# A change to a kernel

A Trainium2 kernel in Tile for eight cores. Each change is traced through the code before it is run; then its result is given, and at the end why.

## The reference

~~~python
import jax, jax.numpy as jnp
from jax import lax
import numpy as np
D_MODEL = 1024
BATCH = 1
SEQ = 1024
DEPTH = 1
PLE_DIM = 256
HG_HEADS = 4
HG_DK = 128
HG_DV = 128
HG_KW = HG_HEADS * HG_DK
HG_VW = HG_HEADS * HG_DV
HG_CHUNK = 64
FOX_HEADS = 8
FOX_DH = 64
FOX_W = FOX_HEADS * FOX_DH
FOX_BLOCK = 128
D_FF = ((-(-8 * D_MODEL // 3) + 255) // 256) * 256
EPS = 1e-6
OFF_HG_Q = 0
OFF_HG_F = OFF_HG_Q + HG_KW
OFF_HG_I = OFF_HG_F + HG_KW
OFF_HG_G = OFF_HG_I + HG_VW
OFF_FOX_Q = OFF_HG_G + HG_VW
OFF_FOX_K = OFF_FOX_Q + FOX_W
OFF_FOX_V = OFF_FOX_K + FOX_W
OFF_FOX_F = OFF_FOX_V + FOX_W
OFF_GATE = OFF_FOX_F + FOX_HEADS
IN_COLS = OFF_GATE + 2 * D_MODEL
kernel_name = "hgrn2_fox_gated_hybrid"
def rms_norm(x, g):
    xf = x.astype(jnp.float32)
    y = xf * lax.rsqrt(jnp.mean(xf * xf, axis=-1, keepdims=True) + EPS)
    return (y * g.astype(jnp.float32)).astype(x.dtype)
def hgrn2_mixer(q, f_logit, i, g, lb, o_gain):
    B, S, _ = q.shape
    f32 = jnp.float32
    qf = jax.nn.silu(q.astype(f32))
    fg = lb + (1.0 - lb) * jax.nn.sigmoid(f_logit.astype(f32))
    kf = 1.0 - fg
    logf = jnp.log(fg)
    vf = i.astype(f32)
    n = S // HG_CHUNK
    def to_chunks(t, d):
        return t.reshape(B, n, HG_CHUNK, HG_HEADS, d).transpose(1, 0, 3, 2, 4)
    qc = to_chunks(qf, HG_DK)
    kc = to_chunks(kf, HG_DK)
    vc = to_chunks(vf, HG_DV)
    bc = jnp.cumsum(to_chunks(logf, HG_DK), axis=3)
    causal = jnp.tril(jnp.ones((HG_CHUNK, HG_CHUNK), dtype=bool))[:, :, None]
    def step(state, xs):
        qt, kt, vt, bt = xs
        inter = jnp.einsum('bhtc,bhcv->bhtv', qt * jnp.exp(bt), state)
        diff = bt[:, :, :, None, :] - bt[:, :, None, :, :]
        decay = jnp.exp(jnp.where(causal, diff, -jnp.inf))
        scores = jnp.einsum('bhtc,bhsc,bhtsc->bhts', qt, kt, decay)
        intra = jnp.einsum('bhts,bhsv->bhtv', scores, vt)
        b_last = bt[:, :, -1:, :]
        new_state = (jnp.exp(b_last[:, :, 0, :])[..., None] * state
                     + jnp.einsum('bhsc,bhsv->bhcv', kt * jnp.exp(b_last - bt), vt))
        return new_state, inter + intra
    s0 = jnp.zeros((B, HG_HEADS, HG_DK, HG_DV), f32)
    _, o = lax.scan(step, s0, (qc, kc, vc, bc))
    o = o.transpose(1, 0, 3, 2, 4).reshape(B, S, HG_HEADS, HG_DV)
    o = rms_norm(o, o_gain).reshape(B, S, HG_VW)
    o = o * jax.nn.silu(g.astype(f32))
    return o.astype(q.dtype)
def forgetting_attention(q, k, v, f_logit, f_bias, q_gain, k_gain):
    B, S, _ = q.shape
    f32 = jnp.float32
    def heads(t):
        return t.reshape(B, S, FOX_HEADS, FOX_DH).transpose(0, 2, 1, 3)
    qh = rms_norm(heads(q), q_gain).astype(f32)
    kh = rms_norm(heads(k), k_gain).astype(f32)
    vh = heads(v)
    logf = jax.nn.log_sigmoid(f_logit.astype(f32) + f_bias.astype(f32))
    c = jnp.cumsum(logf, axis=1).transpose(0, 2, 1)
    scale = FOX_DH ** -0.5
    outs = []
    for blk in range(S // FOX_BLOCK):
        t0 = blk * FOX_BLOCK
        t1 = t0 + FOX_BLOCK
        s = jnp.einsum('bhtd,bhsd->bhts', qh[:, :, t0:t1], kh[:, :, :t1]) * scale
        s = s + c[:, :, t0:t1, None] - c[:, :, None, :t1]
        mask = (t0 + jnp.arange(FOX_BLOCK))[:, None] >= jnp.arange(t1)[None, :]
        s = jnp.where(mask, s, -jnp.inf)
        pr = jax.nn.softmax(s, axis=-1).astype(vh.dtype)
        outs.append(jnp.einsum('bhts,bhsd->bhtd', pr, vh[:, :, :t1]))
    o = jnp.concatenate(outs, axis=2)
    return o.transpose(0, 2, 1, 3).reshape(B, S, FOX_W)
def setup_float32(seed: int = 0) -> dict:
    key = jax.random.key(0)
    ks = jax.random.split(key, 24)
    f32 = jnp.float32
    def w(k, shape, fan_in):
        return jax.random.normal(k, shape, f32) * (fan_in ** -0.5)
    def gain(k, shape):
        return 1.0 + 0.02 * jax.random.normal(k, shape, f32)
    return {
        "x": jax.random.normal(ks[0], (BATCH, SEQ, D_MODEL), f32),
        "p": jax.random.normal(ks[1], (DEPTH, BATCH, SEQ, PLE_DIM), f32),
        "norm_mix_g": gain(ks[2], (DEPTH, D_MODEL)),
        "w_in": w(ks[3], (DEPTH, D_MODEL, IN_COLS), D_MODEL),
        "hg_lb_logits": 0.1 * jax.random.normal(ks[4], (DEPTH + 1, HG_KW), f32),
        "hg_onorm_g": gain(ks[5], (DEPTH, HG_DV)),
        "fox_f_bias": jax.random.uniform(ks[6], (DEPTH, FOX_HEADS), f32, minval=1.0, maxval=4.0),
        "fox_q_norm_g": gain(ks[7], (DEPTH, FOX_DH)),
        "fox_k_norm_g": gain(ks[8], (DEPTH, FOX_DH)),
        "w_branch_a": w(ks[9], (DEPTH, HG_VW, D_MODEL), HG_VW),
        "w_branch_b": w(ks[10], (DEPTH, FOX_W, D_MODEL), FOX_W),
        "w_out": w(ks[11], (DEPTH, D_MODEL, D_MODEL), D_MODEL),
        "norm_ffn_g": gain(ks[12], (DEPTH, D_MODEL)),
        "w_ffn_gate": w(ks[13], (DEPTH, D_MODEL, D_FF), D_MODEL),
        "w_ffn_up": w(ks[14], (DEPTH, D_MODEL, D_FF), D_MODEL),
        "w_ffn_down": w(ks[15], (DEPTH, D_FF, D_MODEL), D_FF),
        "norm_ple_g": gain(ks[16], (DEPTH, D_MODEL)),
        "w_ple_gate": w(ks[17], (DEPTH, D_MODEL, D_MODEL), D_MODEL),
        "w_ple_proj": w(ks[18], (DEPTH, PLE_DIM, D_MODEL), PLE_DIM),
    }
def reference_float32(x, p, norm_mix_g, w_in, hg_lb_logits, hg_onorm_g, fox_f_bias, fox_q_norm_g,
              fox_k_norm_g, w_branch_a, w_branch_b, w_out, norm_ffn_g, w_ffn_gate, w_ffn_up,
              w_ffn_down, norm_ple_g, w_ple_gate, w_ple_proj):
    lower_bounds = jnp.cumsum(jax.nn.softmax(hg_lb_logits.astype(jnp.float32), axis=0), axis=0)
    for layer in range(DEPTH):
        h = rms_norm(x, norm_mix_g[layer])
        z = h @ w_in[layer]
        y_a = hgrn2_mixer(z[..., OFF_HG_Q:OFF_HG_F], z[..., OFF_HG_F:OFF_HG_I],
                          z[..., OFF_HG_I:OFF_HG_G], z[..., OFF_HG_G:OFF_FOX_Q],
                          lower_bounds[layer], hg_onorm_g[layer])
        y_b = forgetting_attention(z[..., OFF_FOX_Q:OFF_FOX_K], z[..., OFF_FOX_K:OFF_FOX_V],
                                   z[..., OFF_FOX_V:OFF_FOX_F], z[..., OFF_FOX_F:OFF_GATE],
                                   fox_f_bias[layer], fox_q_norm_g[layer], fox_k_norm_g[layer])
        gate_a = jax.nn.sigmoid(z[..., OFF_GATE:OFF_GATE + D_MODEL])
        gate_b = jax.nn.sigmoid(z[..., OFF_GATE + D_MODEL:IN_COLS])
        merged = gate_a * (y_a @ w_branch_a[layer]) + gate_b * (y_b @ w_branch_b[layer])
        x = x + merged @ w_out[layer]
        hf = rms_norm(x, norm_ffn_g[layer])
        x = x + (jax.nn.silu(hf @ w_ffn_gate[layer]) * (hf @ w_ffn_up[layer])) @ w_ffn_down[layer]
        hp = rms_norm(x, norm_ple_g[layer])
        x = x + jax.nn.sigmoid(hp @ w_ple_gate[layer]) * (p[layer] @ w_ple_proj[layer])
    return x
_drawn_inputs = setup_float32
def setup_float32(seed=0):
    import zlib
    import numpy as np
    out = dict(_drawn_inputs(seed))
    spreads = {}
    factors = {'norm_mix_g': 5.052,
     'hg_lb_logits': 8.0,
     'hg_onorm_g': 7.57,
     'fox_q_norm_g': 8.0,
     'fox_k_norm_g': 8.0,
     'norm_ffn_g': 14.751,
     'norm_ple_g': 200.0,
     'w_ple_gate': 22.848,
     'p': 8.0,
     'w_ple_proj': 8.0}
    for name, (base, spread) in spreads.items():
        noise = np.random.default_rng([zlib.crc32(name.encode()), seed]).standard_normal(out[name].shape)
        drawn = base * np.exp(spread * noise) if base else spread * noise
        out[name] = __import__('jax').numpy.asarray(drawn.astype(out[name].dtype))
    for name, factor in factors.items():
        out[name] = (out[name] * factor).astype(out[name].dtype)
    return out
def setup_inputs():
    return {k: jnp.asarray(v).astype(jnp.bfloat16) for k, v in setup_float32(0).items()}
def reference(**inputs):
    out = reference_float32(**{k: v.astype(jnp.float32) for k, v in inputs.items()})
    return jax.tree.map(lambda v: v.astype(jnp.bfloat16), out)
~~~

## The kernel

This version passes the check below. Parts that the changes do not touch are left out, as marked.

~~~python
import numpy as np
import ml_dtypes
import concourse.bass as bass
import concourse.tile as tile
from concourse import mybir
from concourse.replica_groups import PhysicalAddress, get_dma_mask_from_physical, logical_to_physical_core_id
BF = mybir.dt.bfloat16
FH = mybir.dt.float16
F32 = mybir.dt.float32
U8 = mybir.dt.uint8
AF = mybir.ActivationFunctionType
ALU = mybir.AluOpType
AX = mybir.AxisListType
EPS = 1e-6
def input_shard_spec():
    return {}
def _tables():
    i = np.arange(128)
    s, t = i[:, None], i[None, :]
    neg = -1e30
    idn = np.eye(128, dtype=np.float32)
    mask_n = np.where(t > s, neg, 0.0)
# ... lines 23 to 32 left out
def kernel(tc, ins, outs):
    nc = tc.nc
    V, S, P, T = nc.vector, nc.scalar, nc.gpsimd, nc.tensor
# ... lines 36 to 40 left out
    D = bass.ds
# ... lines 42 to 46 left out
    with st:
        const = st.enter_context(tc.tile_pool(name="const", bufs=1))
        ring = st.enter_context(tc.tile_pool(name="ring", bufs=10))
        ps = st.enter_context(tc.tile_pool(name="ps", bufs=1, space=bass.MemoryType.PSUM))
        mix = ExitStack()
        mx = mix.enter_context(tc.tile_pool(name="mix", bufs=1, side="right"))
        early = ExitStack()
        ea = early.enter_context(tc.tile_pool(name="early", bufs=1))
        def psm():
            return ps.tile([128, 512], F32, name="m", tag="m", bufs=5)
        def pst(dt=FH):
            return ps.tile([128, 8, 128], dt, name="t", tag="t", bufs=2)
        bfc = const.tile([128, 384], BF, name="bfc")
        fhc = const.tile([128, 128], FH, name="fhc")
        f32c = const.tile([128, 256], F32, name="f32c")
        u8c = const.tile([128, 256], U8, name="u8c")
        halfc = const.tile([128, 1], F32, name="halfc")
        gainr = const.tile([26, 128], BF, name="gainr")
        gain = const.tile([128, 26], F32, name="gain")
        xo = const.tile([128, 1024], BF, name="xo")
        po = const.tile([128, 256], BF, name="po")
        fqg = const.tile([128, 64], BF, name="fqg")
        fkg = const.tile([128, 64], BF, name="fkg")
        gg = const.tile([128, 64], F32, name="gg")
        fb = const.tile([128, 1], BF, name="fb")
        ong = const.tile([128, 128], BF, name="ong")
        idb, idh = bfc[:, 0:128], fhc[:, :]
        nhalf = const.tile([128, 8], F32, name="nhalf")
        zc = const.tile([128, 1], F32, name="zc")
        V.memset(nhalf[:], -0.5)
        V.memset(zc[:], 0.0)
        epsc = const.tile([128, 1], F32, name="epsc")
        V.memset(epsc[:], EPS)
        wraw = ea.tile([128, 8, 706], BF, name="wraw")
        wv = w_in.rearrange("(k p) c -> p k c", p=128)
        V.memset(wraw[:, :, 321:322], 0.0)
        xs = [ea.tile([128, 1024], BF, name="xt", tag="xt", bufs=8) for _ in range(8)]
        def load_x(i):
            base = (half if i < 4 else oth) * 512 + (i % 4) * 128
            nc.sync.dma_start(out=xs[i][:], in_=x[D(base, 128), :])
        def load_w(eng, o, src, n):
            eng.dma_start(out=wraw[:, :, o : o + n], in_=wv[:, :, D(src, n)])
        sp = nc.sync
        S.dma_start(out=bfc[:], in_=bfc_d[:, :])
        load_x(0)
        S.dma_start(out=gainr[0:8, :], in_=ins["norm_mix_g"][0].rearrange("(k p) -> k p", p=128))
        S.dma_start(out=gainr[24:26, :], in_=ins["hg_lb_logits"][:, D(head * 128, 128)])
# ... lines 94 to 114 left out
        pay_a = const.tile([128, 8, 128], FH, name="pay_a")
        pay_b = const.tile([128, 8, 64], FH, name="pay_b")
        rcv_a = const.tile([128, 8, 128], FH, name="rcv_a")
        rcv_b = const.tile([128, 8, 64], FH, name="rcv_b")
        sga = const.tile([128, 2048], FH, name="sga")
        pp = const.tile([128, 1024], FH, name="pp")
        hg = const.tile([128, 8, 128], FH, name="hg")
        P.memset(pay_a[:], 0.0)
        def wtile(pieces, pool=None, after=None):
            t = (pool or ring).tile([128, 8, 512], BF, name="w", tag="w")
            if after is not None:
                P.tensor_copy(t[0:1, 0, 0:512:256], after)
            for dst, src in pieces(t):
                nc.sync.dma_start(out=dst, in_=src)
            return t
        kp = lambda ap: ap.rearrange("(k p) c -> p k c", p=128)
        def w_gu(n, pool=None, after=None):
            return wtile(lambda t: [(t[:, :, 0:256], kp(ins["w_ffn_gate"][0][:, n * 256 : n * 256 + 256])), (t[:, :, 256:512], kp(ins["w_ffn_up"][0][:, n * 256 : n * 256 + 256]))], pool, after)
        def w_dn(n, pool=None, after=None):
            m = 4 if n < 5 else 2
            return wtile(lambda t: [(t[:].rearrange("p (k a) c -> p k (a c)", a=2)[:, 0:m, :], kp(ins["w_ffn_down"][0][n * 512 : n * 512 + m * 128, :]))], pool, after)
        def w_gate(n):
            return wtile(lambda t: [(t[:], kp(w_in[:, 3592 + n * 512 : 4104 + n * 512]))])
# ... lines 138 to 147 left out
        wgu, wdn = {}, {}
        wgu[0] = w_gu(0)
        V.tensor_copy(fhc[:], bfc[:, 0:128])
        wsc = mx.tile([128, 8, 706], FH, name="wsc")
        def scale_w(a, b, ks=range(8), act=()):
            for k in ks:
                if k in act:
                    S.activation(wsc[:, k, a:b], wraw[:, k, a:b], AF.Copy, scale=gain[:, k : k + 1])
                else:
                    V.tensor_scalar(wsc[:, k, a:b], wraw[:, k, a:b], gain[:, k : k + 1], None, ALU.mult)
        hT = mx.tile([128, 8, 1024], FH, name="hT")
        qx = mx.tile([128, 8, 64], FH, name="qx")
        kx = mx.tile([128, 8, 64], FH, name="kx")
        vv = mx.tile([128, 8, 192], FH, name="vv")
        vf = mx.tile([128, 8, 65], FH, name="vf")
        gs = mx.tile([128, 4, 128], FH, name="gs")
        lgl = mx.tile([128, 8], F32, name="lgl")
        qT = mx.tile([67, 1024], FH, name="qT")
        kT = mx.tile([67, 1024], FH, name="kT")
        ss = mx.tile([128, 8], F32, name="ss")
        rs = mx.tile([128, 8], F32, name="rs")
        rq = mx.tile([128, 8, 2], F32, name="rq")
        def stat(i):
            S.activation(pp[:], xs[i][:], AF.Square, scale=1.0 / 32, accum_out=ss[:, i : i + 1])
            P.tensor_scalar(rs[:, i : i + 1], ss[:, i : i + 1], EPS, None, ALU.add)
            P.tensor_tensor(out=rs[:, i : i + 1], in0=rs[:, i : i + 1], in1=nhalf[:, 0:1], op=ALU.pow)
        def norm_x(i):
            xn = ea.tile([128, 1024], FH, name="xn", tag="xn", bufs=3)
            V.tensor_scalar(xn[:], xs[i][:], rs[:, i : i + 1], None, ALU.mult)
            return xn
        def norm_t(xn):
            tp = pst()
            for k in range(8):
                T.transpose(tp[:, k, :], xn[:, k * 128 : (k + 1) * 128], idh)
            return tp
        def norm_e(i, tp, evac):
            evac(hT[:, :, i * 128 : (i + 1) * 128], tp[:])
        def proj_mm(i, pa=None, a=0, b=321):
            pa = pa or psm()
            for k in range(8):
                T.matmul(pa[:, a:b], hT[:, k, i * 128 : (i + 1) * 128], wsc[:, k, a:b], start=(k == 0), stop=(k == 7))
            return pa
        def proj_sq(i, pa):
            for h in range(2):
                j2 = mx.tile([128, 64], FH, name="j2", tag="j2", bufs=2)
                S.activation(j2[:], pa[:, h * 64 : h * 64 + 64], AF.Square, scale=0.125, accum_out=rq[:, i, h : h + 1])
        def proj_rq(i):
            S.activation(rq[:, i, :], rq[:, i, :], AF.Ln, bias=epsc[:])
            S.activation(rq[:, i, :], rq[:, i, :], AF.Exp, scale=-0.5)
        def proj_v(i, pa):
            S.copy(vv[:, i, :], pa[:, 128:320])
        def proj_lgl(i, pa):
            V.tensor_scalar(lgl[:, i : i + 1], pa[:, 320:321], fb[:], None, ALU.add)
        def proj_qk(i, pa):
            if i < 6:
                proj_lgl(i, pa)
            V.scalar_tensor_tensor(qx[:, i, :], pa[:, 0:64], rq[:, i, 0:1], gg[:], ALU.mult, ALU.mult)
            V.tensor_scalar(kx[:, i, :], pa[:, 64:128], rq[:, i, 1:2], None, ALU.mult)
        def proj_rq_pool(i):
            P.tensor_scalar(rq[:, i, :], rq[:, i, :], EPS, None, ALU.add)
            P.tensor_tensor(out=rq[:, i, :], in0=rq[:, i, :], in1=nhalf[:, 0:2], op=ALU.pow)
        def proj_gs_a(i, pa):
            S.activation(gs[:, i, :], pa[:, 322:450], AF.Sigmoid)
        def proj_gs_m(i, pa):
            V.tensor_tensor(out=gs[:, i, :], in0=gs[:, i, :], in1=pa[:, 322:450], op=ALU.mult)
        kx3 = mx.tile([128, 8, 3], FH, name="kx3")
        lg = mx.tile([128, 8], F32, name="lg")
        la = mx.tile([128, 8], F32, name="la")
        le = mx.tile([128, 8], F32, name="le")
        ncs = mx.tile([128, 8], F32, name="ncs")
        P.memset(kx3[:, :, 0:1], 1.0)
        P.memset(le[:, 0:1], 0.0)
        def c_in():
            V.tensor_copy(lg[:, D(half * 4, 4)], lgl[:, 0:4])
            V.tensor_copy(lg[:, D(oth * 4, 4)], lgl[:, 4:8])
            V.tensor_scalar(la[:], lg[:], -1.0, None, ALU.mult)
            V.tensor_tensor(out=la[:], in0=la[:], in1=lg[:], op=ALU.max)
            V.tensor_scalar(lg[:], lg[:], 0.0, None, ALU.min)
        def c_ls():
            S.activation(la[:], la[:], AF.Exp, scale=-1.0)
            S.activation(la[:], la[:], AF.Ln, bias=1.0)
            V.tensor_tensor(out=lg[:], in0=lg[:], in1=la[:], op=ALU.subtract)
            V.tensor_tensor_scan(le[:, 1:8], lg[:, 0:7], zc[:].to_broadcast([128, 7]), 0.0, ALU.add, ALU.add)
        def c_sum():
            pc = psm()
            T.matmul(pc[:, 0:8], f32c[:, 0:128], lg[:], start=True, stop=False)
            T.matmul(pc[:, 0:8], f32c[:, 128:256], le[:], start=False, stop=True)
            V.tensor_scalar(ncs[:], pc[:, 0:8], -1.0, None, ALU.mult)
            V.tensor_copy(kx3[:, :, 1], ncs[:])
            V.tensor_tensor(out=kx3[:, :, 2], in0=ncs[:], in1=kx3[:, :, 1], op=ALU.subtract)
        def fox_t(lh):
            o = half if lh == 0 else oth
            tp = pst()
            for i in range(4):
                T.transpose(tp[0:64, i, :], qx[:, lh * 4 + i, :], idh)
                T.transpose(tp[0:64, 4 + i, :], kx[:, lh * 4 + i, :], idh)
            V.tensor_copy(qT[0:64, D(o * 512, 512)].rearrange("p (i t) -> p i t", i=4), tp[0:64, 0:4, :])
            V.tensor_copy(kT[0:64, D(o * 512, 512)].rearrange("p (i t) -> p i t", i=4), tp[0:64, 4:8, :])
            P.tensor_copy(vf[:, D(o * 4, 4), 0:64], vv[:, lh * 4 : lh * 4 + 4, 0:64])
        lb = const.tile([128, 2], F32, name="lb")
        ldif = const.tile([128, 1], F32, name="ldif")
        noml = const.tile([128, 1], F32, name="noml")
        Bo = mx.tile([128, 513], F32, name="Bo")
        B2 = mx.tile([128, 513], F32, name="B2")
        ko = mx.tile([128, 512], FH, name="ko")
        ke = mx.tile([128, 512], FH, name="ke")
        sg = mx.tile([128, 512], F32, name="sg")
        sq = mx.tile([128, 512], FH, name="sq")
        qs = mx.tile([128, 512], FH, name="qs")
        qe = mx.tile([128, 512], FH, name="qe")
        qh = sq
        k2 = mx.tile([128, 512], FH, name="k2")
        dec = mx.tile([128, 4], F32, name="dec")
        kn = mx.tile([128, 4, 128], FH, name="kn")
        kn2 = mx.tile([128, 3, 128], FH, name="kn2")
        Ss = [mx.tile([128, 128], F32, name="S%d" % j) for j in range(3)]
        Sb = [mx.tile([128, 128], BF, name="Sb%d" % j) for j in range(4)]
        X = {w: mx.tile([128, 512], FH, name="X%d" % w) for w in (64, 32, 16, 8)}
        qd = mx.tile([128, 512], BF, name="qd")
        kd = mx.tile([128, 512], BF, name="kd")
        zt = mx.tile([128, 128], FH, name="zt")
# ... lines 269 to 273 left out
        def dtile():
            return mx.tile([128, 512], F32, name="d", tag="d", bufs=5)
        def win(ap, w):
            return ap.rearrange("p (n w) -> p n w", w=w)
        Bt = Bo[:, 1:513]
        def diff(eng, w, first):
            d = dtile()
            eng.tensor_tensor(out=win(d[:], w), in0=win(Bt, w), in1=Bo[:, first:513:w].unsqueeze(2).to_broadcast([128, 512 // w, w]) if first else Bo[:, 0:512:w].unsqueeze(2).to_broadcast([128, 512 // w, w]), op=ALU.subtract)
            return d
        def H_in(a):
            pz = psm()
            for k in range(8):
                T.matmul(pz[:], wsc[:, k, a : a + 128], hT[:, k, 0:512], start=(k == 0), stop=(k == 7))
            return pz
        def H_scan():
            S.preload_act_table_set("natural_log_exp_and_others")
            S.activation(Bo[:, 1:513], sg[:], AF.Ln, scale=lb[:, 1:2], bias=lb[:, 0:1])
            V.tensor_tensor_scan(Bo[:, 1:513], Bo[:, 1:513], zc[:].to_broadcast([128, 512]), 0.0, ALU.add, ALU.add)
        def H_inter_q():
            d = diff(P, 128, 0)
            S.activation(qe[:], d[:], AF.Exp)
        def H_inter_k():
            d = diff(P, 128, 128)
            S.activation(k2[:, 0:384], d[:, 0:384], AF.Exp, scale=-1.0)
            P.tensor_tensor(out=k2[:, 0:384], in0=k2[:, 0:384], in1=ko[:, 0:384], op=ALU.mult)
        def H_kv_a():
            tp = pst()
            for j in range(3):
                T.transpose(tp[:, j, :], k2[:, j * 128 : (j + 1) * 128], idh)
            return tp
        def H_kv_a_ev(tp):
            S.copy(kn2[:], tp[:, 0:3, :])
        def H_kv_b():
            skv = psm()
            for j in range(3):
                T.matmul(skv[:, j * 128 : (j + 1) * 128], kn2[:, j, :], vv[:, j, 64:192], start=True, stop=True)
            V.tensor_copy(Ss[0][:], skv[:, 0:128])
            P.tensor_copy(Sb[1][:], Ss[0][:])
            for j in range(2):
                V.scalar_tensor_tensor(Ss[j + 1][:], Ss[j][:], dec[:, j + 1 : j + 2], skv[:, (j + 1) * 128 : (j + 2) * 128], ALU.mult, ALU.add)
                P.tensor_copy(Sb[j + 2][:], Ss[j + 1][:])
        def H_qh():
            S.activation(qh[:], Bt, AF.Exp)
            P.tensor_tensor(out=qh[:], in0=qh[:], in1=qs[:], op=ALU.mult)
        def H_level(w, eng, mul=V):
            H_level_exp(w, diff(eng, 2 * w, w), mul)
        def H_level_exp(w, d, mul):
            e3 = win(X[w][:], 2 * w)
            S.activation(e3[:, :, 0:w], win(d[:], 2 * w)[:, :, 0:w], AF.Exp, scale=-1.0)
            S.activation(e3[:, :, w : 2 * w], win(d[:], 2 * w)[:, :, w : 2 * w], AF.Exp)
            mul.tensor_tensor(out=e3[:, :, 0:w], in0=e3[:, :, 0:w], in1=win(ko[:], 2 * w)[:, :, 0:w], op=ALU.mult)
            mul.tensor_tensor(out=e3[:, :, w : 2 * w], in0=e3[:, :, w : 2 * w], in1=win(qs[:], 2 * w)[:, :, w : 2 * w], op=ALU.mult)
        def H_diag_exp(d):
            S.activation(qd[:], d[:], AF.Exp)
            S.activation(kd[:], d[:], AF.Exp, scale=-1.0)
        def gate_mm(n, k0, k1, pz=None):
            if pz is None:
                pz = ps.tile([128, 512], F32, name="g", tag="g", bufs=1)
            for k in range(k0, k1):
                T.matmul(pz[:], hg[:, k, :], wgate[n][:, k, :], start=(k == 0), stop=(k == 7))
            return pz
        def gate(n):
            pz = gate_mm(n, 0, 8)
            S.copy(sga[:, n * 512 : n * 512 + 512], pz[:])
        poT = const.tile([128, 2, 128], BF, name="poT")
        def p_proj_a():
            tp = pst(BF)
            for k in range(2):
                T.transpose(tp[:, k, :], po[:, k * 128 : k * 128 + 128], idb)
            S.copy(poT[:], tp[:, 0:2, :])
        def p_proj_b(n):
            wppv = wpp[:].rearrange("p a b -> p (a b)")
            pz = psm()
            for k in range(2):
                T.matmul(pz[:], poT[:, k, :], wppv[:, k * 1024 + n * 512 : k * 1024 + n * 512 + 512], start=(k == 0), stop=(k == 1))
            return pz
        def p_proj_c(n, pz):
            S.activation(pp[:, n * 512 : n * 512 + 512], pz[:], AF.Copy, scale=0.5)
        ET = mybir.EngineType
# ... lines 353 to 359 left out
        tp = norm_t(norm_x(0))
# ... lines 361 to 364 left out
        tp = norm_t(norm_x(1))
        stat(2)
        V.tensor_tensor(out=gg[:], in0=fqg[:], in1=fkg[:], op=ALU.mult)
# ... lines 368 to 373 left out
        tp = norm_t(xn2)
# ... lines 375 to 380 left out
        tp = norm_t(xn3)
# ... lines 382 to 393 left out
        tp = norm_t(xn4)
# ... lines 395 to 416 left out
        tp = norm_t(xn5)
        xn6 = norm_x(6)
        gps = ps.tile([128, 26], BF, name="gg", tag="g", bufs=1)
        T.transpose(gps[:], gainr[:], bfc[0:26, 0:26])
        V.tensor_copy(gain[:, 8:26], gps[:, 8:26])
        V.tensor_tensor(out=ldif[:], in0=gain[:, 24:25], in1=gain[:, 25:26], op=ALU.subtract)
# ... lines 423 to 432 left out
        P.tensor_tensor(out=gs[:], in0=gs[:], in1=ong[:].unsqueeze(1).to_broadcast([128, 4, 128]), op=ALU.mult)
        V.tensor_tensor(out=hg[:], in0=hT[:, :, D(head * 128, 128)], in1=gain[:, 0:8].unsqueeze(2).to_broadcast([128, 8, 128]), op=ALU.mult)
        tp = norm_t(xn6)
# ... lines 436 to 438 left out
        tp = norm_t(xn7)
        norm_e(7, tp, V.tensor_copy)
        H_scan()
        V.tensor_tensor(out=qs[:], in0=sq[:], in1=pzq[:], op=ALU.mult)
        fox_t(0)
        dq, dk, d64, d16 = diff(P, 128, 0), diff(P, 128, 128), diff(P, 128, 64), diff(P, 32, 16)
# ... lines 445 to 449 left out
        d32 = diff(V, 64, 32)
# ... lines 451 to 460 left out
        P.tensor_tensor(out=k2[:, 0:384], in0=k2[:, 0:384], in1=ko[:, 0:384], op=ALU.mult)
        V.tensor_tensor(out=qe[:], in0=qe[:], in1=qs[:], op=ALU.mult)
        proj_lgl(6, pa6)
        dd = diff(P, 8, 4)
        pa = proj_mm(7)
        proj_lgl(7, pa)
# ... lines 467 to 472 left out
        V.tensor_tensor(out=dec[:], in0=Bo[:, 128:513:128], in1=Bo[:, 0:512:128], op=ALU.subtract)
        S.activation(dec[:], dec[:], AF.Exp)
        H_level_exp(64, d64, P)
        d8 = diff(P, 16, 8)
        early.close()
        ringb = st.enter_context(tc.tile_pool(name="ringb", bufs=3, reuse_waits="tile"))
        lt = mix.enter_context(tc.tile_pool(name="late", bufs=1, side="right", reuse_waits="tile"))
        wgu[1] = w_gu(1)
        wdn[0] = w_dn(0)
        wgu[2] = w_gu(2, ringb)
        sc = lt.tile([128, 512], FH, name="sc")
        def H_scores_a():
            pA = ps.tile([128, 512], F32, name="g", tag="g", bufs=1)
            T.matmul(pA[:], zt[:], qs[:], start=True, stop=False, skip_group_check=True)
            for j in range(4):
                for w in (64, 32, 16):
                    for i in range(64 // w):
                        a = 2 * w * i
                        kk = j * 128 + a
                        T.matmul(pA[a : a + w, kk + w : kk + 2 * w], X[w][:, kk : kk + w], X[w][:, kk + w : kk + 2 * w], start=False, stop=True, skip_group_check=True)
            S.copy(sc[:], pA[:])
        def H_scores_d(l, r):
            pX = psm()
            for j in range(4):
                c = slice(j * 128, (j + 1) * 128)
                T.matmul(pX[:, c], l[:, c], r[:, c], start=True, stop=True)
            return pX
        def H_merge(k, pX):
            v4 = lambda ap: ap.rearrange("p (j t) -> p j t", j=4)
            V.copy_predicated(v4(sc[:]), u8c[:, 128 * k : 128 * k + 128].unsqueeze(1).to_broadcast([128, 4, 128]), v4(pX[:]))
        ya = k2
        def H_out_mm():
            po_ = ps.tile([128, 512], F32, name="g", tag="g", bufs=1)
            for j in range(4):
                c = slice(j * 128, (j + 1) * 128)
                T.matmul(po_[:, c], sc[:, c], vv[:, j, 64:192], start=True, stop=False)
                if j:
                    T.matmul(po_[:, c], qe[:, c], Sb[j][:], start=False, stop=False)
                T.matmul(po_[:, c], qh[:, c], Sb[0][:], start=False, stop=True)
            return po_
        def H_out_sq(po_):
            sso = lt.tile([128, 4], F32, name="sso")
            for j in range(4):
                junk = lt.tile([128, 128], FH, name="junk", tag="junk", bufs=2)
                S.activation(junk[:, 0:128], po_[:, j * 128 : (j + 1) * 128], AF.Square, scale=128 ** -0.5, accum_out=sso[:, j : j + 1])
            S.activation(sso[:], sso[:], AF.Ln, bias=epsc[:])
            S.activation(sso[:], sso[:], AF.Exp, scale=-0.5)
            return sso
        def H_fin(po_, sso):
            tp = pst()
            for j in range(4):
                c = slice(j * 128, (j + 1) * 128)
                V.scalar_tensor_tensor(ya[:, c], po_[:, c], sso[:, j : j + 1], gs[:, j, :], ALU.mult, ALU.mult)
                T.transpose(tp[:, j, :], ya[:, j * 128 : (j + 1) * 128], idh)
            V.tensor_copy(pay_a[:, D(half * 4, 4), :], tp[:, 0:4, :])
        mm = lt.tile([128, 8, 2], F32, name="mm")
        nm = lt.tile([128, 8], FH, name="nm")
        def F_max(i, b):
            n = (i + 1) * 128
            c0, c1 = b * 512, min(n, b * 512 + 512)
            last = c1 == n
            sp_ = psm()
            T.matmul(sp_[:, 0 : c1 - c0], qT[:, i * 128 : n], kT[:, c0:c1], start=True, stop=not last)
            if last:
                T.matmul(sp_[:, c1 - c0 - 128 : c1 - c0], idb, bfc[:, 128:256], start=False, stop=True)
            V.reduce_max(mm[:, i, b : b + 1], sp_[:, 0 : c1 - c0], AX.X)
        def F_neg(h):
            s4 = slice(h * 4, h * 4 + 4)
            if h:
                V.tensor_tensor(out=mm[:, s4, 0], in0=mm[:, s4, 0], in1=mm[:, s4, 1], op=ALU.max)
            V.tensor_scalar(nm[:, s4], mm[:, s4, 0], -1.0, None, ALU.mult)
        def F_mrow(h):
            tp = pst()
            for i in range(4):
                T.transpose(tp[64:65, i, :], nm[:, h * 4 + i : h * 4 + i + 1], idh)
            V.tensor_copy(qT[64:65, h * 512 : h * 512 + 512].rearrange("p (i t) -> p i t", i=4), tp[64:65, 0:4, :])
        pT = [lt.tile([128, 1024 - 128 * j], FH, name="pT%d" % j) for j in range(8)]
        def F_exp(h, j):
            t0, t1 = max(j * 128, h * 512), h * 512 + 512
            sp_ = psm()
            dg = t0 == j * 128
            T.matmul(sp_[:, 0 : t1 - t0], kT[:, j * 128 : j * 128 + 128], qT[:, t0:t1], start=True, stop=not dg)
            if dg:
                T.matmul(sp_[:, 0:128], idb, bfc[:, 256:384], start=False, stop=True)
            S.activation(pT[j][:, t0 - j * 128 : t1 - j * 128], sp_[:, 0 : t1 - t0], AF.Exp)
        def F_pv(i):
            ov = psm()
            for j in range(i + 1):
                T.matmul(ov[:, 0:65], pT[j][:, (i - j) * 128 : (i - j + 1) * 128], vf[:, j, :], start=(j == 0), stop=(j == i))
            rd = lt.tile([128, 1], F32, name="rd", tag="rd", bufs=3)
            V.reciprocal(rd[:], ov[:, 64:65])
            V.tensor_scalar(pay_b[:, i, :], ov[:, 0:64], rd[:], None, ALU.mult)
        xch = tc.collective(replica_groups=[list(range(8))], shared_outs=[rcv_a[:], rcv_b[:]], sems=2)
        cc = xch.__enter__()
        e2 = sg
        e2b = lt.tile([128, 512], FH, name="e2b")
        pf = psm()
        for k in range(8):
            T.matmul(pf[:], wsc[:, k, 578:706], hT[:, k, 512:1024], start=(k == 0), stop=(k == 7))
        proj_qk(7, pa)
        H_kv_a_ev(H_kv_a())
        pz0 = gate_mm(0, 0, 2)
        c_sum()
        fox_t(1)
        gate_mm(0, 2, 5, pz0)
        tp = pst()
        for i in range(8):
            T.transpose(tp[64:67, i, :], kx3[:, i, :], idh)
        S.copy(kT[64:67, 0:512].rearrange("p (i t) -> p i t", i=4), tp[64:67, 0:4])
        S.copy(kT[64:67, 512:1024].rearrange("p (i t) -> p i t", i=4), tp[64:67, 4:8])
        gate_mm(0, 5, 8, pz0)
        S.activation(e2[:], pf[:], AF.Abs)
        S.activation(e2[:], e2[:], AF.Exp, scale=-1.0)
        S.activation(e2[:], e2[:], AF.Ln, bias=1.0)
        S.copy(sga[:, 0:512], pz0[:])
        for i in range(4):
            F_max(i, 0)
        pz1 = gate_mm(1, 0, 2)
        H_level_exp(32, d32, P)
        H_level_exp(16, d16, P)
        F_neg(0)
        V.scalar_tensor_tensor(e2[:], pf[:], 0.0, e2[:], ALU.min, ALU.subtract)
        F_max(4, 0)
        gate_mm(1, 2, 4, pz1)
        F_mrow(0)
        F_max(4, 1)
        F_max(5, 0)
        gate_mm(1, 4, 8, pz1)
        S.activation(e2[:], e2[:], AF.Exp)
        S.activation(B2[:, 0:512], e2[:], AF.Ln, scale=lb[:, 1:2], bias=lb[:, 0:1])
        S.copy(sga[:, 512:1024], pz1[:])
        V.tensor_scalar(dd[:], dd[:], 80.0, -80.0, ALU.min, ALU.max)
        P.tensor_scalar(ke[:], e2[:], noml[:], lb[:, 1:2], ALU.mult, ALU.add)
        H_level_exp(8, d8, P)
        V.tensor_tensor_scan(B2[:, 0:512], B2[:, 0:512], zc[:].to_broadcast([128, 512]), 0.0, ALU.add, ALU.add)
        F_max(5, 1)
        pz2 = ps.tile([128, 512], F32, name="t2", tag="t", bufs=2)
        gate_mm(2, 0, 3, pz2)
        F_max(6, 0)
        H_diag_exp(dd)
        gate_mm(2, 3, 5, pz2)
        F_max(6, 1)
        S.activation(e2b[:], B2[:, 0:512], AF.Exp, scale=-1.0, bias=B2[:, 511:512])
        F_max(7, 0)
        P.tensor_tensor(out=qd[:], in0=qd[:], in1=qs[:], op=ALU.mult)
        P.tensor_tensor(out=kd[:], in0=kd[:], in1=ko[:], op=ALU.mult)
        S.activation(qh[:], Bt, AF.Exp)
        P.tensor_tensor(out=qh[:], in0=qh[:], in1=qs[:], op=ALU.mult)
        F_max(7, 1)
        F_exp(0, 0)
        F_exp(0, 1)
        H_scores_a()
        F_neg(1)
        V.tensor_tensor(out=ke[:], in0=ke[:], in1=e2b[:], op=ALU.mult)
        F_mrow(1)
        F_exp(0, 2)
        F_exp(0, 3)
        H_kv_b()
        pB = H_scores_d(X[8], X[8])
        H_merge(0, pB)
        F_exp(1, 0)
        F_exp(1, 1)
        gate_mm(2, 5, 8, pz2)
        S.copy(sga[:, 1024:1536], pz2[:])
        pC = H_scores_d(kd, qd)
        H_merge(1, pC)
        tp = pst()
        for j in range(4):
            T.transpose(tp[:, j, :], ke[:, j * 128 : (j + 1) * 128], idh)
        V.tensor_copy(kn[:], tp[:, 0:4, :])
        F_exp(1, 2)
        sp = psm()
        for j in range(4):
            T.matmul(sp[:, 0:128], kn[:, j, :], vv[:, 4 + j, 64:192], start=(j == 0), stop=(j == 3))
# ... lines 647 to 649 left out
        for i in range(2):
            F_pv(i)
        sso = H_out_sq(po_)
        for j in range(4, 8):
            F_exp(1, j)
        for i in range(2, 4):
            F_pv(i)
        H_fin(po_, sso)
        cc.remote_dma_broadcast_einops(rcv_a[:], pay_a[:], remote_sem=cc.sems[0], rearrange="R p S f -> S p R f")
        for i in range(4, 8):
            F_pv(i)
        cc.remote_dma_broadcast_einops(rcv_b[:], pay_b[:], remote_sem=cc.sems[1], rearrange="R p S f -> S p R f")
        wgu[3] = w_gu(3, ringb, pay_b[0:1, 7, 0:2])
        wdn[1] = w_dn(1, ringb, pay_b[0:1, 7, 0:2])
        p_proj_a()
        pz3 = gate_mm(3, 0, 8, psm())
        tc.keep_in_program_order(S.preload_act_table_set("silu_and_others"))
        S.activation(sga[:, 0:1536], sga[:, 0:1536], AF.Tanh, scale=0.5)
        S.activation(sga[:, 1536:2048], pz3[:], AF.Tanh, scale=0.5)
        cc.wait_inc(cc.sems[0], 16, acquire=[rcv_a[:]])
        cc.wait_inc(cc.sems[1], 16, acquire=[rcv_b[:]])
        xch.__exit__(None, None, None)
        mix.close()
        dn = st.enter_context(tc.tile_pool(name="dense", bufs=1, side="right", reuse_waits="tile"))
        ring2 = st.enter_context(tc.tile_pool(name="ring2", bufs=4, side="right", reuse_waits="tile"))
        wgu[4] = w_gu(4, None, rcv_b[0:1, 0, 0:2])
        wgu[5] = w_gu(5)
        wdn[2] = w_dn(2)
        wgu[6] = w_gu(6, ring2)
        wgu[7] = w_gu(7, ring2)
        wdn[3] = w_dn(3, ring2)
        wgu[8] = w_gu(8, ring2)
        wgu[9] = w_gu(9)
        wdn[4] = w_dn(4)
        wgu[10] = w_gu(10)
        wdn[5] = w_dn(5)
        wple = [wtile(lambda t, n=n: [(t[:], kp(ins["w_ple_gate"][0][:, n * 512 : n * 512 + 512]))]) for n in range(2)]
        yT = dn.tile([128, 8, 128], FH, name="yT")
        def get_a():
            V.tensor_copy(yT[:, 0:4, :], rcv_a[:, D(half * 4, 4), :])
        def get_b():
            tp = pst()
            for a in range(4):
                T.transpose(tp[:, a, :], rcv_b[:, 2 * a : 2 * a + 2, :].rearrange("p h d -> p (h d)"), idh)
            S.copy(yT[:, 4:8, :], tp[:, 0:4, :])
        mg = dn.tile([128, 1024], FH, name="mg")
        mt = [dn.tile([128, 512], FH, name="mt%d" % n) for n in range(4)]
        def branch(b, n):
            wb = wbr[b][:].rearrange("p (k a) c -> p k (a c)", a=2)
            pu = psm()
            for k in range(4):
                T.matmul(pu[:], yT[:, 4 * b + k, :], wb[:, k, n * 512 : n * 512 + 512], start=(k == 0), stop=(k == 3))
            return pu
        def gated(b, n, pu):
            o = b * 1024 + n * 512
            V.scalar_tensor_tensor(mt[2 * b + n][:], sga[:, o : o + 512], 1.0, pu[:], ALU.add, ALU.mult)
# ... lines 706 to 715 left out
        mgT = dn.tile([128, 8, 128], FH, name="mgT")
        def flip(src, hh):
            tp = pst()
            for k in range(4):
                T.transpose(tp[:, k, :], src[:, (hh * 4 + k) * 128 : (hh * 4 + k + 1) * 128], idh)
            return tp
        pz1 = [psm(), psm()]
        def w_out_mm(kh, n):
            for k in range(kh * 4, kh * 4 + 4):
                T.matmul(pz1[n][:], mgT[:, k, :], wout[n][:, k, :], start=(k == 0), stop=(k == 7))
        tp = flip(mg, 0)
# ... lines 727 to 730 left out
        tp = flip(mg, 1)
# ... lines 732 to 734 left out
        x1 = dn.tile([128, 1024], FH, name="x1")
        hfT = dn.tile([128, 8, 128], BF, name="hfT")
        def x1_half(n):
            c = slice(n * 512, n * 512 + 512)
            V.scalar_tensor_tensor(x1[:, c], pz1[n][:], 0.5, xo[:, c], ALU.mult, ALU.add)
        def hf_half(n, tp):
            V.tensor_tensor(out=hfT[:, 4 * n : 4 * n + 4, :], in0=tp[:, 0:4, :], in1=gain[:, 8 + 4 * n : 12 + 4 * n].unsqueeze(2).to_broadcast([128, 4, 128]), op=ALU.mult)
        def gu_mm(n, pz, k0, k1):
            for k in range(k0, k1):
                T.matmul(pz[:], hfT[:, k, :], wgu[n][:, k, :], start=(k == 0), stop=(k == 7))
# ... lines 745 to 751 left out
        tp = flip(x1, 1)
        hf_half(1, tp)
        gu_mm(1, pg[1], 0, 4)
        def rstd_of(xf, name, f=1.0, parts=2):
            s_ = dn.tile([128, 2], F32, name=name)
            r_ = dn.tile([128, 1], F32, name=name + "r")
            j_ = dn.tile([128, 1024], FH, name="junk2", tag="junk2", bufs=1)
# ... lines 759 to 761 left out
            if parts == 2:
                P.tensor_scalar(r_[:], s_[:, 0:1], s_[:, 1:2], EPS * f * f, ALU.add, ALU.add)
            else:
                P.tensor_scalar(r_[:], s_[:, 0:1], EPS * f * f, None, ALU.add)
            P.tensor_tensor(out=r_[:], in0=r_[:], in1=nhalf[:, 0:1], op=ALU.pow)
            return r_
        r1 = rstd_of(x1, "r1", parts=1)
        hid = dn.tile([128, 2816], BF, name="hid")
        hidT = dn.tile([128, 22, 128], BF, name="hidT")
        pd = [psm(), psm()]
        def down(m, cols=(0, 1)):
            wv_ = wdn[m][:].rearrange("p (k a) c -> p k (a c)", a=2)
            for k in range(m * 4, min(22, m * 4 + 4)):
                for n in cols:
                    T.matmul(pd[n][:], hidT[:, k, :], wv_[:, k % 4, n * 512 : n * 512 + 512], start=(k == 0), stop=(k == 21))
        def hid_t(n):
            tp = pst(BF)
            for q in range(2):
                T.transpose(tp[:, q, :], hid[:, n * 256 + q * 128 : n * 256 + q * 128 + 128], idb)
            V.tensor_copy(hidT[:, 2 * n : 2 * n + 2, :], tp[:, 0:2, :])
        def scale_ple(j, k0, k1):
            for k in range(k0, k1):
                V.tensor_scalar(wple[j][:].bitcast(FH)[:, k, :], wple[j][:, k, :], gain[:, 16 + k : 17 + k], None, ALU.mult)
        for n in range(11):
            pz = pg[n] if n < 2 else psm()
            gu_mm(n, pz, 4 if n < 2 else 0, 8)
            if n == 2:
                hid_t(0)
            if n >= 2:
                hid_t(n - 1)
            sl = dn.tile([128, 256], F32, name="sl", tag="sl", bufs=3)
            S.activation(sl[:], pz[:, 0:256], AF.Silu, scale=r1[:])
            V.scalar_tensor_tensor(hid[:, n * 256 : n * 256 + 256], pz[:, 256:512], r1[:], sl[:], ALU.mult, ALU.mult)
            if n in (3, 5, 7):
                down((n - 3) // 2)
            if n == 9:
                scale_ple(0, 0, 4)
        x2 = dn.tile([128, 1024], FH, name="x2")
        hpT = dn.tile([128, 8, 128], FH, name="hpT")
        def x2_half(n):
            c = slice(n * 512, n * 512 + 512)
            V.tensor_tensor(out=x2[:, c], in0=pd[n][:], in1=x1[:, c], op=ALU.add)
        def hp_half(n, ev):
            tp = pst()
            for k in range(4):
                T.transpose(tp[:, k, :], x2[:, (n * 4 + k) * 128 : (n * 4 + k + 1) * 128], idh)
            ev(hpT[:, 4 * n : 4 * n + 4, :], tp[:, 0:4, :])
        pq = {}
        def ple_mm(n, k0, k1):
            if k0 == 0:
                pq[n] = psm()
            for k in range(k0, k1):
                T.matmul(pq[n][:, 0:256], hpT[:, k, :], wple[n // 2][:].bitcast(FH)[:, k, (n % 2) * 256 : (n % 2) * 256 + 256], start=(k == 0), stop=(k == 7))
        down(3, (0,))
        hid_t(10)
        scale_ple(0, 4, 8)
        down(4, (0,))
        down(5, (0,))
        x2_half(0)
        scale_ple(1, 0, 8)
        down(3, (1,))
        s2 = dn.tile([128, 3], F32, name="s2")
        s3 = dn.tile([128, 1], F32, name="s3")
        r2 = dn.tile([128, 1], F32, name="r2")
        j2_ = dn.tile([128, 1024], FH, name="junk3")
        def sq2(n, a, b):
            S.activation(j2_[:, a:b], x2[:, a:b], AF.Square, scale=1.0 / 16, accum_out=s2[:, n : n + 1])
        sq2(0, 0, 512)
        V.tensor_scalar(s3[:], s2[:, 0:1], EPS * 4, None, ALU.add)
        down(4, (1,))
        hp_half(0, S.copy)
        down(5, (1,))
        for n in range(2):
            c = slice(n * 256, n * 256 + 256)
# ... lines 836 to 838 left out
        V.scalar_tensor_tensor(r2[:], s2[:, 1:2], s2[:, 2:3], s3[:], ALU.add, ALU.add)
        P.tensor_tensor(out=r2[:], in0=r2[:], in1=nhalf[:, 0:1], op=ALU.pow)
        ple_mm(0, 0, 4)
        hp_half(1, V.tensor_copy)
        ple_mm(1, 0, 4)
        def eight(mask):
            out_mask = 0
            while out_mask.bit_count() < 8:
                out_mask |= mask & -mask
                mask &= mask - 1
            return out_mask
        oo = dn.tile([128, 1024], BF, name="oo")
        og = [ring.tile([128, 8, 512], BF, name="w", tag="w") for n in range(2)]
        ogq = [og[n // 2][:, :, (n % 2) * 256 : (n % 2) * 256 + 256] for n in range(4)]
        with tc.collective(replica_groups=[list(range(8))], shared_outs=[og[0][:], og[1][:]], sems=4) as cc:
            for n in range(4):
                c = slice(n * 256, n * 256 + 256)
                ple_mm(n, 4 if n < 2 else 0, 8)
                pz = pq[n]
                sl = dn.tile([128, 256], FH, name="sl2", tag="sl2", bufs=4)
                S.activation(sl[:], pz[:, 0:256], AF.Tanh, scale=r2[:])
                V.scalar_tensor_tensor(sl[:], sl[:], 1.0, pp[:, c], ALU.add, ALU.mult)
                V.tensor_tensor(out=oo[:, c], in0=sl[:], in1=x2[:, c], op=ALU.add)
# ... lines 862 to 881 left out
~~~

## The check

Each version is built for the chip and then run in the instruction-level simulator with its race detector on. The run must end, and the outputs must be finite and agree with the reference within bounds. A version can fail by a data race, a semaphore race, a deadlock, NaN or inf, wrong values, a read of memory that it has not written, or a refusal by the build. The simulator fills memory that was never written with NaN and refuses most reads of bytes that still belong to an earlier tile. Tile gives a tile its slot at its first write; tiles of one tag take their slots in the order in which the code first writes them, while other ready work may be reordered; a deadlock over slots is found when the kernel is built. The race detector takes semaphore waits and drains, with what follows from them, as order. Queue order serves between TensorE's matmuls and transposes, except in the row-tile case below; on another engine it does not order a compute instruction's write after an earlier compute instruction's read, whatever the distance. It also counts as data races, when nothing orders them, two engines on one PSUM bank and 32-partition quadrant, reads included; two matmuls from different row tiles of one tiling mode into one bank and quadrant; and two Pool instructions in which different Q7 cores both read or both write the same 16 partitions, the cores being counted from each operand's start partition. A wait on an engine's compute instruction covers its earlier compute instructions. Most reads of SBUF or PSUM bytes last written under another tensor's name are refused, padding included.

## Change 1, to the kernel above

~~~diff
--- before.py
+++ after.py
@@ -480,9 +480,10 @@
         wgu[1] = w_gu(1)
         wdn[0] = w_dn(0)
         wgu[2] = w_gu(2, ringb)
+        wgu[3] = w_gu(3, ringb)
         sc = lt.tile([128, 512], FH, name="sc")
         def H_scores_a():
-            pA = ps.tile([128, 512], F32, name="g", tag="g", bufs=1)
+            pA = psm()
             T.matmul(pA[:], zt[:], qs[:], start=True, stop=False, skip_group_check=True)
             for j in range(4):
                 for w in (64, 32, 16):
@@ -570,49 +571,52 @@
         for k in range(8):
             T.matmul(pf[:], wsc[:, k, 578:706], hT[:, k, 512:1024], start=(k == 0), stop=(k == 7))
         proj_qk(7, pa)
+        V.tensor_scalar(dd[:], dd[:], 80.0, -80.0, ALU.min, ALU.max)
         H_kv_a_ev(H_kv_a())
         pz0 = gate_mm(0, 0, 2)
         c_sum()
         fox_t(1)
-        gate_mm(0, 2, 5, pz0)
+        S.activation(e2[:], pf[:], AF.Abs)
+        S.activation(e2[:], e2[:], AF.Exp, scale=-1.0)
+        S.activation(e2[:], e2[:], AF.Ln, bias=1.0)
         tp = pst()
         for i in range(8):
             T.transpose(tp[64:67, i, :], kx3[:, i, :], idh)
-        S.copy(kT[64:67, 0:512].rearrange("p (i t) -> p i t", i=4), tp[64:67, 0:4])
-        S.copy(kT[64:67, 512:1024].rearrange("p (i t) -> p i t", i=4), tp[64:67, 4:8])
+        for h in range(2):
+            V.tensor_copy(kT[64:67, h * 512 : h * 512 + 512].rearrange("p (i t) -> p i t", i=4), tp[64:67, 4 * h : 4 * h + 4])
+        gate_mm(0, 2, 5, pz0)
+        F_max(0, 0)
+        F_max(1, 0)
         gate_mm(0, 5, 8, pz0)
-        S.activation(e2[:], pf[:], AF.Abs)
-        S.activation(e2[:], e2[:], AF.Exp, scale=-1.0)
-        S.activation(e2[:], e2[:], AF.Ln, bias=1.0)
+        F_max(2, 0)
+        F_max(3, 0)
+        H_level_exp(32, d32, P)
         S.copy(sga[:, 0:512], pz0[:])
-        for i in range(4):
-            F_max(i, 0)
+        H_level_exp(16, d16, P)
         pz1 = gate_mm(1, 0, 2)
-        H_level_exp(32, d32, P)
-        H_level_exp(16, d16, P)
         F_neg(0)
         V.scalar_tensor_tensor(e2[:], pf[:], 0.0, e2[:], ALU.min, ALU.subtract)
         F_max(4, 0)
+        S.activation(e2[:], e2[:], AF.Exp)
+        S.activation(B2[:, 0:512], e2[:], AF.Ln, scale=lb[:, 1:2], bias=lb[:, 0:1])
         gate_mm(1, 2, 4, pz1)
         F_mrow(0)
         F_max(4, 1)
         F_max(5, 0)
         gate_mm(1, 4, 8, pz1)
-        S.activation(e2[:], e2[:], AF.Exp)
-        S.activation(B2[:, 0:512], e2[:], AF.Ln, scale=lb[:, 1:2], bias=lb[:, 0:1])
-        S.copy(sga[:, 512:1024], pz1[:])
-        V.tensor_scalar(dd[:], dd[:], 80.0, -80.0, ALU.min, ALU.max)
         P.tensor_scalar(ke[:], e2[:], noml[:], lb[:, 1:2], ALU.mult, ALU.add)
         H_level_exp(8, d8, P)
+        F_max(5, 1)
         V.tensor_tensor_scan(B2[:, 0:512], B2[:, 0:512], zc[:].to_broadcast([128, 512]), 0.0, ALU.add, ALU.add)
-        F_max(5, 1)
+        H_diag_exp(dd)
+        S.copy(sga[:, 512:1024], pz1[:])
         pz2 = ps.tile([128, 512], F32, name="t2", tag="t", bufs=2)
         gate_mm(2, 0, 3, pz2)
         F_max(6, 0)
-        H_diag_exp(dd)
-        gate_mm(2, 3, 5, pz2)
+        H_scores_a()
         F_max(6, 1)
         S.activation(e2b[:], B2[:, 0:512], AF.Exp, scale=-1.0, bias=B2[:, 511:512])
+        gate_mm(2, 3, 5, pz2)
         F_max(7, 0)
         P.tensor_tensor(out=qd[:], in0=qd[:], in1=qs[:], op=ALU.mult)
         P.tensor_tensor(out=kd[:], in0=kd[:], in1=ko[:], op=ALU.mult)
@@ -621,25 +625,24 @@
         F_max(7, 1)
         F_exp(0, 0)
         F_exp(0, 1)
-        H_scores_a()
+        gate_mm(2, 5, 8, pz2)
         F_neg(1)
         V.tensor_tensor(out=ke[:], in0=ke[:], in1=e2b[:], op=ALU.mult)
+        S.copy(sga[:, 1024:1536], pz2[:])
         F_mrow(1)
         F_exp(0, 2)
         F_exp(0, 3)
         H_kv_b()
-        pB = H_scores_d(X[8], X[8])
-        H_merge(0, pB)
         F_exp(1, 0)
         F_exp(1, 1)
-        gate_mm(2, 5, 8, pz2)
-        S.copy(sga[:, 1024:1536], pz2[:])
-        pC = H_scores_d(kd, qd)
-        H_merge(1, pC)
         tp = pst()
         for j in range(4):
             T.transpose(tp[:, j, :], ke[:, j * 128 : (j + 1) * 128], idh)
         V.tensor_copy(kn[:], tp[:, 0:4, :])
+        pB = H_scores_d(X[8], X[8])
+        pC = H_scores_d(kd, qd)
+        H_merge(0, pB)
+        H_merge(1, pC)
         F_exp(1, 2)
         sp = psm()
         for j in range(4):
@@ -652,20 +655,18 @@
         sso = H_out_sq(po_)
         for j in range(4, 8):
             F_exp(1, j)
-        for i in range(2, 4):
-            F_pv(i)
+        p_proj_a()
+        pz3 = gate_mm(3, 0, 8, psm())
+        S.copy(sga[:, 1536:2048], pz3[:])
         H_fin(po_, sso)
         cc.remote_dma_broadcast_einops(rcv_a[:], pay_a[:], remote_sem=cc.sems[0], rearrange="R p S f -> S p R f")
-        for i in range(4, 8):
+        for i in range(2, 8):
             F_pv(i)
         cc.remote_dma_broadcast_einops(rcv_b[:], pay_b[:], remote_sem=cc.sems[1], rearrange="R p S f -> S p R f")
-        wgu[3] = w_gu(3, ringb, pay_b[0:1, 7, 0:2])
         wdn[1] = w_dn(1, ringb, pay_b[0:1, 7, 0:2])
-        p_proj_a()
-        pz3 = gate_mm(3, 0, 8, psm())
         tc.keep_in_program_order(S.preload_act_table_set("silu_and_others"))
-        S.activation(sga[:, 0:1536], sga[:, 0:1536], AF.Tanh, scale=0.5)
-        S.activation(sga[:, 1536:2048], pz3[:], AF.Tanh, scale=0.5)
+        for n in range(2):
+            S.activation(sga[:, n * 1024 : n * 1024 + 1024], sga[:, n * 1024 : n * 1024 + 1024], AF.Tanh, scale=0.5)
         cc.wait_inc(cc.sems[0], 16, acquire=[rcv_a[:]])
         cc.wait_inc(cc.sems[1], 16, acquire=[rcv_b[:]])
         xch.__exit__(None, None, None)
@@ -779,8 +780,8 @@
             for q in range(2):
                 T.transpose(tp[:, q, :], hid[:, n * 256 + q * 128 : n * 256 + q * 128 + 128], idb)
             V.tensor_copy(hidT[:, 2 * n : 2 * n + 2, :], tp[:, 0:2, :])
-        def scale_ple(j, k0, k1):
-            for k in range(k0, k1):
+        def scale_ple(j):
+            for k in range(4, 8):
                 V.tensor_scalar(wple[j][:].bitcast(FH)[:, k, :], wple[j][:, k, :], gain[:, 16 + k : 17 + k], None, ALU.mult)
         for n in range(11):
             pz = pg[n] if n < 2 else psm()
@@ -794,31 +795,33 @@
             V.scalar_tensor_tensor(hid[:, n * 256 : n * 256 + 256], pz[:, 256:512], r1[:], sl[:], ALU.mult, ALU.mult)
             if n in (3, 5, 7):
                 down((n - 3) // 2)
-            if n == 9:
-                scale_ple(0, 0, 4)
         x2 = dn.tile([128, 1024], FH, name="x2")
         hpT = dn.tile([128, 8, 128], FH, name="hpT")
         def x2_half(n):
             c = slice(n * 512, n * 512 + 512)
             V.tensor_tensor(out=x2[:, c], in0=pd[n][:], in1=x1[:, c], op=ALU.add)
-        def hp_half(n, ev):
+        def hp_half(n):
             tp = pst()
             for k in range(4):
                 T.transpose(tp[:, k, :], x2[:, (n * 4 + k) * 128 : (n * 4 + k + 1) * 128], idh)
-            ev(hpT[:, 4 * n : 4 * n + 4, :], tp[:, 0:4, :])
+            if n:
+                V.tensor_copy(hpT[:, 4:8, :], tp[:, 0:4, :])
+            else:
+                for k in range(4):
+                    S.activation(hpT[:, k, :], tp[:, k, :], AF.Copy, scale=gain[:, 16 + k : 17 + k])
         pq = {}
         def ple_mm(n, k0, k1):
             if k0 == 0:
                 pq[n] = psm()
             for k in range(k0, k1):
-                T.matmul(pq[n][:, 0:256], hpT[:, k, :], wple[n // 2][:].bitcast(FH)[:, k, (n % 2) * 256 : (n % 2) * 256 + 256], start=(k == 0), stop=(k == 7))
+                T.matmul(pq[n][:, 0:256], hpT[:, k, :], (wple[n // 2][:].bitcast(FH) if k >= 4 else wple[n // 2][:])[:, k, (n % 2) * 256 : (n % 2) * 256 + 256], start=(k == 0), stop=(k == 7))
         down(3, (0,))
         hid_t(10)
-        scale_ple(0, 4, 8)
+        scale_ple(0)
         down(4, (0,))
         down(5, (0,))
         x2_half(0)
-        scale_ple(1, 0, 8)
+        scale_ple(1)
         down(3, (1,))
         s2 = dn.tile([128, 3], F32, name="s2")
         s3 = dn.tile([128, 1], F32, name="s3")
@@ -829,7 +832,7 @@
         sq2(0, 0, 512)
         V.tensor_scalar(s3[:], s2[:, 0:1], EPS * 4, None, ALU.add)
         down(4, (1,))
-        hp_half(0, S.copy)
+        hp_half(0)
         down(5, (1,))
         for n in range(2):
             c = slice(n * 256, n * 256 + 256)
@@ -839,7 +842,7 @@
         V.scalar_tensor_tensor(r2[:], s2[:, 1:2], s2[:, 2:3], s3[:], ALU.add, ALU.add)
         P.tensor_tensor(out=r2[:], in0=r2[:], in1=nhalf[:, 0:1], op=ALU.pow)
         ple_mm(0, 0, 4)
-        hp_half(1, V.tensor_copy)
+        hp_half(1)
         ple_mm(1, 0, 4)
         def eight(mask):
             out_mask = 0
~~~

### Trace

1. The hunks in order.
 - `wgu[3]` moves into `ringb` (3 slots) early, without its `after` copy. `pA` moves from tag `g` (1 bank) to tag `m` (5 banks).
 - The `dd` clamp, the `e2` activations, `H_level_exp`, `F_max`, `H_diag_exp` and `H_scores_a` are reordered. The `kT[64:67]` evacuation moves from ScalarE to VectorE.
 - `pz2` (tag `t`) finishes and is copied earlier. `H_merge(0)` and `H_merge(1)` follow both `H_scores_d` calls.
 - `p_proj_a` and `pz3` move ahead of `H_fin`, with a plain copy into `sga[:, 1536:2048]`. The Tanh becomes two calls of 1024 columns.
 - `scale_ple(j)` scales only k = 4..7. `hp_half(0)` multiplies `hpT[:, 0:4]` by `gain[:, 16:20]`. `ple_mm` reads raw BF weights for k < 4.

2. Does `ringb` run out of slots? The printed tiles are `wgu[2]`, `wgu[3]` and `wdn[1]`, in that order: three tiles for `bufs=3`. The set is unchanged, so no tile waits for a release. The `P.tensor_copy` into `wdn[1]` from `pay_b` remains and is followed by its DMA into the same tile, which Tile tracks as a write after a write.

3. Tag `g`: order is now `gg`, pz0, pz1, then `po_` (its call is among the left-out lines 647 to 649). `S.copy(sga[:, 0:512], pz0[:])` precedes `pz1 = gate_mm(1, 0, 2)`, and `S.copy(sga[:, 512:1024], pz1[:])` precedes any later user. One bank suffices in code order.

4. Tag `m`, five banks. While `pf` lives, the others are `pc` and single `F_max` tiles, so at most a few are open. At `H_scores_a`, `pf` has been read for the last time by the `ALU.min, ALU.subtract` line. `pA` waits for X64, X32 and X16, whose `H_level_exp` calls all stand earlier in the code, and is freed by `S.copy(sc[:], pA[:])`. Later `pB` and `pC` are open together, two of five. `pz3` opens one bank and is freed by its copy. In code order no allocation waits for something behind it, so no slot cycle appears.

5. Tag `t`, two banks. `pz2` holds one from `gate_mm(2, 0, 3, pz2)` to `S.copy(sga[:, 1024:1536], pz2[:])`, which now stands before `F_mrow(1)`. Before the change it overlapped `F_mrow(1)`, so pressure falls.

6. Does the moved `pA` lose its clearing matmul? `T.matmul(pA[:], zt[:], qs[:], start=True, ...)` still writes all 512 columns on 128 partitions, so the bits of the whole bank are cleared and set before the small matmuls add. Its bank position does not matter. `sc` is written whole by the copy before `H_merge(0, pB)` and `H_merge(1, pC)`, and the two merges keep their order.

7. In the reordered elementwise lines, `dd` is clamped in place before `H_diag_exp(dd)`. `e2` runs Abs, Exp, Ln, subtract, Exp, Ln into `B2`, in that sequence still. `ke` is written from `e2` before it is multiplied by `e2b`, which follows the `B2` scan. The transposes of `ke` follow the multiply. Tile puts semaphores between engines for these tracked tiles.

8. `kT[64:67]`: VectorE reads PSUM partitions 64..66 and writes SBUF partitions 64..66 in FH, two calls of 4 x 128. The operands are legal; the first `F_max` stands after them in code.

9. `sga`: columns 1536..2047 now come from `S.copy(..., pz3[:])`, written before the two Tanh calls over 0..1023 and 1024..2047. All 2048 columns are written first. The values pass through FH once more, as the other 1536 columns already did.

10. The PLE hunk: who writes `wple` for k < 4? The DMA in `wtile`, under the same tile name, in BF. `scale_ple` overwrites only k = 4..7 with FH bits, and `ple_mm` bitcasts just for `k >= 4`. Representations agree with the readers. FH stationary against BF moving also occurs in `gate_mm` (`hg` FH, `wgate` BF from `wtile`), so the operand pair is one the builder takes. The algebra is right: the gain multiplies either factor of the product.

11. Does `hpT` hold the scaled number? `hpT = dn.tile([128, 8, 128], FH, ...)`, and FH is float16, whose largest finite value is 65504. The new write is `S.activation(hpT[:, k, :], tp[:, k, :], AF.Copy, scale=gain[:, 16 + k : 17 + k])`, and `tp` carries `x2` without its rstd: `r2` is applied only at `S.activation(sl[:], pz[:, 0:256], AF.Tanh, scale=r2[:])`.

12. Gain size: `norm_ple_g` has factor 200.0 on 1 + 0.02·normal, so about 190 to 210. The `gain` columns are filled by `V.tensor_copy(gain[:, 8:26], gps[:, 8:26])`, unscaled. Could the 200 be folded elsewhere? `s2` sums (x2/16)², which is 4·mean(x2²), plus `EPS * 4`, so `r2` is half the rstd, exactly the half that sigmoid-by-tanh needs. Nothing removes 200 from the gain. The loading of `gainr` rows 16..23 lies in left-out lines, but the passing `scale_ple` used these columns as the whole PLE gain.

13. Size of `x2`: `norm_ffn_g` has factor 14.751, so hf has rms about 14.75, and so have the gate and up products, their weights having variance 1/1024. silu(gate) has rms about 14.75/√2 = 10.4, and times up gives about 154. `w_ffn_down` has variance 1/2816 over 2816 terms, so the FFN output has rms about 154, and `x1` adds little. `x2` itself fits FH easily.

14. Scaled: 154 · 200 = 30800 rms. The limit 65504 is reached at |x2| of about 327, or 2.1 standard deviations: about 3 percent of elements, some 17 of each token's 512 scaled columns. The old form put the gain on weights of std about 22.848/32 = 0.71, giving 143, with a maximum below about 1000: safe. The new place overflows to infinity at the FH write. The Trainium skill gives ScalarE's compute as fp32 internal, so the overflow arises at the output cast; it does not say how the cast treats overflow. IEEE float16 gives inf.

15. Onward: `ple_mm` sums infinities times weights of either sign. With around 17 per row, +inf and -inf meet in the PSUM sum and give NaN. Tanh keeps NaN, and `oo` carries it to the output. `hp_half(1)` stays unscaled with its scaled weights, so only k < 4 is affected, but every output column sums over k < 4.

16. Weighing: the reordering and slot moves close on their lines. The float16 overflow of `hpT[:, 0:4, :]` depends only on the data and holds on every schedule. The forecast is non-finite values from the PLE gate; a saturating cast would be the main way to finite output instead.

Verdict before the run: it produces NaN or inf (chance of passing: 5 in 100).

### Result

The version produced NaN or inf.

~~~text
concourse.bass_interp.WorkerFailure: Worker process crashed during simulation: 1 (exit code 1), 2 (exit code 1), 3 (exit code 1), 4 (exit code 1), 5 (exit code 1), 6 (exit code 1), 7 (exit code 1), 8 (exit code 1)
Worker 1 raised bass_rust.NonfiniteError: the PE array's copy of I-1511's weights has 552 nonfinite elements, 3.369140625%
(The other workers' errors are in this exception's `raised`, and on stderr.)
~~~

## Trying a fix

Step 14 found it: the message's 552 nonfinite elements, 3.369140625% of a 128 by 128 weight block, match its estimate for `hpT`. A repair must shrink both gain paths equally, exactly and in float16, then restore the factor in `r2`, since both share one sum.

~~~diff
--- before.py
+++ after.py
@@ -420,4 +420,5 @@
         T.transpose(gps[:], gainr[:], bfc[0:26, 0:26])
         V.tensor_copy(gain[:, 8:26], gps[:, 8:26])
+        V.tensor_scalar(gain[:, 16:24], gain[:, 16:24], 1.0 / 64, None, ALU.mult)
         V.tensor_tensor(out=ldif[:], in0=gain[:, 24:25], in1=gain[:, 25:26], op=ALU.subtract)
         S.activation(lb[:, 0:1], ldif[:], AF.Sigmoid)
@@ -842,4 +843,5 @@
         V.scalar_tensor_tensor(r2[:], s2[:, 1:2], s2[:, 2:3], s3[:], ALU.add, ALU.add)
         P.tensor_tensor(out=r2[:], in0=r2[:], in1=nhalf[:, 0:1], op=ALU.pow)
+        P.tensor_scalar(r2[:], r2[:], 64.0, None, ALU.mult)
         ple_mm(0, 0, 4)
         hp_half(1)
~~~

The gain falls to about 3.1, so `hpT` has rms near 480 and overflows only above |x2| of about 20000. Weights for k >= 4 shrink alike, and `r2` times 64 restores the logit exactly. No tile is added. The risks are a left-out reader of gain columns 16 to 23, which is unlikely, and a race or wrong value elsewhere in the reordered code that the nonfinite stop hid. Chance of passing: 84 in 100.

The patched version passed the check.

The run confirms that the patch cures the overflow, on the simulator only, since the patched version was not run on a chip. The change's gain split and reordering are kept, at the price of one VectorE and one Pool instruction. "restores the logit exactly" is too strong: the smaller weights can round as float16 subnormals. "unlikely" about a left-out reader of the gain was a guess. "A repair must shrink both gain paths equally" is too strong as well: putting the gain back on the weights for k < 4 would also keep `hpT` in range, but would undo the split. The factor could also go into `sq2`'s scale and the `EPS * 4` term.

## Why change 1 failed

The deciding rule is the range of float16, the dtype that the code gives `hpT`: a gain may be folded into such a tile only where the product fits before normalisation. Before the change `scale_ple` protected these lines, with the gain on the small weights and plain `x2` in `hpT`.

On a chip (not run) the same products exceed float16. Infinity and clamping both corrupt the gate, so a chip would be harmed too.

The trace in hindsight. The forecast was right, by the right cause; steps 11 to 14 decided it.

Step 4 is false in "the others are `pc` and single `F_max` tiles": `pa` is also open beside `pf`, since `proj_qk(7, pa)` follows the `pf` matmuls. That does not change its finding.

Step 15's NaN sum was not reached: the run stopped at the weights. Step 14's doubt about the cast is settled for the simulator only, where it gave nonfinite values. Step 3 rested partly on left-out lines for `po_`. The patched version keeps the reordering and slot moves that the trace closed, and it passed.

To carry over. When a gain moves from a weight to an activation stored in float16, multiply the gain's real size by the activation's size before its normalisation, and compare the tail, not just the rms, with 65504.
